# A change to a kernel

A Trainium2 kernel in Tile. Each change is traced through the code before it is run; then its result is given, and at the end why.

## The inputs

From the reference program:

~~~python
D_MODEL = 1024
BATCH = 1
SEQ = 256
DEPTH = 2
GRID_W = 64
CTX_LEN = 256
HEAD_DIM = 64
N_BRANCH = 4
BRANCH_W = 256
MLA_HEADS = 4
MLA_NOPE = 64
MLA_ROPE = 32
MLA_V = 64
MLA_Q_RANK = 256
MLA_KV_RANK = 256
ML_HEADS = 4
ML_HEAD_DIM = 64
ML_CHUNK = 128
WG_HEADS = 4
WG_KV_HEADS = 2
WINDOW = 128
Q_BLOCK = 128
FN_GROUPS = 4
FN_GROUP_W = 64
D_FF = 2816
ROPE_BASE = 10000.0
EPS = 1e-6
IN_SPLITS = (MLA_Q_RANK, MLA_KV_RANK, MLA_ROPE,
             ML_HEADS * ML_HEAD_DIM, ML_HEADS * ML_HEAD_DIM, ML_HEADS * ML_HEAD_DIM, ML_HEADS * ML_HEAD_DIM, 4 * ML_HEADS,
             WG_HEADS * HEAD_DIM, WG_KV_HEADS * HEAD_DIM, WG_KV_HEADS * HEAD_DIM,
             FN_GROUPS * FN_GROUP_W)
D_IN = sum(IN_SPLITS)
kernel_name = "hybrid_dit_mla_mlstm_swa_fnet"
_drawn_inputs = setup_inputs
def setup_inputs(seed: int = 0) -> dict:
    key = jax.random.key(seed)
    ks = jax.random.split(key, 32)
    f32 = jnp.float32
    L, D = DEPTH, D_MODEL
    def nrm(k, shape, scale=1.0):
        return jax.random.normal(k, shape, f32) * scale
    def gain(k, shape):
        return 1.0 + nrm(k, shape, 0.05)
    f_bias = jnp.linspace(3.0, 6.0, ML_HEADS, dtype=f32)
    b_ml_gates = jnp.concatenate([
        nrm(ks[14], (L, ML_HEADS), 0.1),
        f_bias + nrm(ks[15], (L, ML_HEADS), 0.1),
        nrm(ks[16], (L, ML_HEADS), 0.1),
        f_bias + nrm(ks[17], (L, ML_HEADS), 0.1)], axis=-1)
    return {
        "x": nrm(ks[0], (BATCH, SEQ, D)),
        "c": nrm(ks[1], (BATCH, D)),
        "ctx": nrm(ks[2], (BATCH, CTX_LEN, D)),
        "c_ctx": nrm(ks[3], (D,)),
        "w_mod": nrm(ks[4], (L, D, 6 * D), 0.5 * D ** -0.5),
        "b_mod": nrm(ks[5], (L, 6 * D), 0.02),
        "g_pre_mix": gain(ks[6], (L, D)),
        "g_post_mix": gain(ks[7], (L, D)),
        "g_pre_ffn": gain(ks[8], (L, D)),
        "g_post_ffn": gain(ks[9], (L, D)),
        "w_in": nrm(ks[10], (L, D, D_IN), D ** -0.5),
        "g_qa": gain(ks[11], (L, MLA_Q_RANK)),
        "w_uq": nrm(ks[12], (L, MLA_Q_RANK, MLA_HEADS * (MLA_NOPE + MLA_ROPE)), MLA_Q_RANK ** -0.5),
        "g_kva": gain(ks[13], (L, MLA_KV_RANK)),
        "w_ukv": nrm(ks[18], (L, MLA_KV_RANK, MLA_HEADS * (MLA_NOPE + MLA_V)), MLA_KV_RANK ** -0.5),
        "w_ml_conv": nrm(ks[19], (L, 3, 2 * ML_HEADS * ML_HEAD_DIM), 3 ** -0.5),
        "b_ml_gates": b_ml_gates,
        "wg_sink": nrm(ks[20], (L, WG_HEADS), 0.5),
        "w_gate": nrm(ks[21], (L, N_BRANCH, D, D), D ** -0.5),
        "b_gate": nrm(ks[22], (L, N_BRANCH, D), 0.02),
        "w_branch": nrm(ks[23], (L, N_BRANCH, BRANCH_W, D), BRANCH_W ** -0.5),
        "w_out": nrm(ks[24], (L, D, D), D ** -0.5),
        "w_up": nrm(ks[25], (L, D, 2 * D_FF), D ** -0.5),
        "w_ffn_conv": nrm(ks[26], (L, 3, D_FF), 3 ** -0.5),
        "b_ffn_conv": nrm(ks[27], (L, D_FF), 0.02),
        "w_down": nrm(ks[28], (L, D_FF, D), D_FF ** -0.5),
    }
def setup_inputs(seed=0):
    import zlib
    import numpy as np
    out = dict(_drawn_inputs(seed))
    spreads = {}
    factors = {'g_post_ffn': 2.732,
     'g_qa': 8.0,
     'g_kva': 8.0,
     'wg_sink': 8.0,
     'b_gate': 8.0,
     'b_ffn_conv': 7.67}
    for name, (base, spread) in spreads.items():
        noise = np.random.default_rng([zlib.crc32(name.encode()), seed]).standard_normal(out[name].shape)
        drawn = base * np.exp(spread * noise) if base else spread * noise
        out[name] = jnp.asarray(drawn.astype(out[name].dtype))
    for name, factor in factors.items():
        out[name] = (out[name] * factor).astype(out[name].dtype)
    return out
~~~

## The kernel

This version passes the check below. Parts that the changes do not touch are left out, as marked.

~~~python
from contextlib import ExitStack, nullcontext
import numpy as np
import concourse.bass as bass
import concourse.tile as tile
from concourse import mybir
from concourse._compat import with_exitstack
F32 = mybir.dt.float32
F32R = mybir.dt.float32r
BF16 = mybir.dt.bfloat16
I32 = mybir.dt.int32
AF = mybir.ActivationFunctionType
ALU = mybir.AluOpType
AX = mybir.AxisListType
D = 1024
KT = D // 128
SEQ = 256
CTX = 256
T = CTX + SEQ
NT = T // 128
L = 2
D_FF = 2816
NF = D_FF // 128
GRID_W = 64
EPS = 1e-6
BIG = 1e30
MLA_SCALE = 96.0 ** -0.5
WG_SCALE = 0.125
V_BMOD, V_GPRE, V_GPOST, V_GPREF, V_GPOSTF = 0, 48, 56, 64, 72
V_GQA, V_GKVA, V_MLCONV, V_BGATE = 80, 82, 84, 96
V_FCONV, V_FB, V_MLB, V_SINK, V_N = 128, 194, 216, 232, 236
C_ID, C_ONE, C_DFT, C_CC, C_CS = 0, 128, 256, 768, 896
C_WCOS, C_WSIN, C_MCOS, C_MSIN = 1024, 1280, 1536, 1792
C_TU, C_TL, C_K = 2048, 2176, 2304
C_MASK, C_N = 2304, 2816
WMAX = 1024
FG = (8, 7, 7)
NA, NB = 432, 256
KA, KB = 2, 4
AHEAD = 2
# ... lines 40 to 55 left out
    def tables(nf):
        inv = (np.float32(10000.0) ** (-np.arange(nf, dtype=np.float32) / np.float32(nf))).astype(np.float32)
        cos, sin = [], []
        for pos in (row, col):
            a = (inv[:, None] * pos[None, :]).astype(np.float32)
            cos += [np.cos(a.astype(np.float64))] * 2
            sin += [-np.sin(a.astype(np.float64)), np.sin(a.astype(np.float64))]
        return np.concatenate(cos), np.concatenate(sin)
# ... lines 64 to 77 left out
def fm(a):
    return np.swapaxes(a.reshape(a.shape[:-1] + (-1, 128)), -1, -2)
def tiles_fm(w):
    l, k, m = w.shape
    return w.reshape(l, k // 128, 128, m // 128, 128).transpose(0, 3, 2, 1, 4).reshape(l, m // 128, 128, -1)
def pack(x, c, ctx, c_ctx, w_mod, b_mod, g_pre_mix, g_post_mix, g_pre_ffn, g_post_ffn,
         w_in, g_qa, w_uq, g_kva, w_ukv, w_ml_conv, b_ml_gates, wg_sink,
         w_gate, b_gate, w_branch, w_out, w_up, w_ffn_conv, b_ffn_conv, w_down):
    A = {}
# ... lines 87 to 109 left out
        A[n] = t.reshape(L, KT, 128, -1).transpose(0, 2, 1, 3).reshape(L, 128, -1)
# ... lines 111 to 123 left out
    up = tiles_fm(w_up).reshape(L, 2, NF, 128, 1024)
# ... lines 125 to 127 left out
class Net:
    def __init__(self, ctx, tc, A, dbg=None):
        self.tc, self.nc, self.A, self.dbg = tc, tc.nc, A, dbg
        pool = lambda n, **k: ctx.enter_context(tc.tile_pool(name=n, **k))
        self.cp = pool("cp", bufs=1)
        self.wp = pool("wp", bufs=3)
        self.up = pool("up", bufs=16)
        self.hp = pool("hp", bufs=16)
        self.tp = pool("tp", bufs=6)
        self.sp = pool("sp", bufs=3)
        self.dp = pool("dp", bufs=2, space=bass.MemoryType.DRAM)
        self.ps = pool("ps", bufs=4, space=bass.MemoryType.PSUM)
        self.n = 0
    def nm(self, s):
        self.n += 1
        return f"{s}_{self.n}"
    def u(self, shape, dt=F32):
        return self.up.tile([128] + list(shape), dt, tag="u", name=self.nm("u"))
    def t2(self, shape, dt=F32, tag="t2", bufs=None):
        tag = {"kwg": "kr", "P": "pp", "PT": "pp", "ytm": "pp", "dg": "pp", "yt": "pp", "cv": "pp"}.get(tag, tag)
        bufs = {"t2": 8, "rs": 2, "kr": 2, "pp": 5, "tg": 2}[tag]
        return self.tp.tile([128] + list(shape), dt, tag=tag, name=self.nm(tag), bufs=bufs)
    def sm(self, shape, tag, dt=F32, bufs=3):
        return self.sp.tile([128] + list(shape), dt, tag=tag, name=self.nm(tag), bufs=bufs)
    def pg(self, shape):
        return self.ps.tile([128] + list(shape), F32, tag="g", name=self.nm("pg"), bufs=3)
    def pa(self, shape):
        return self.ps.tile([128] + list(shape), F32, tag="a", name=self.nm("pa"), bufs=5)
    def pf(self, shape):
        self.turn = not getattr(self, "turn", False)
        return self.pa(shape) if self.turn else self.pg(shape)
    def weights(self, src, cols, ahead=False):
        nc = self.nc
        st = self.wp.tile([128, WMAX], F32, tag="st", name=self.nm("st"))
        if ahead:
            hi, lo = self.u([WMAX], F32R), self.u([WMAX], F32R)
        else:
            hi = self.wp.tile([128, WMAX], F32R, tag="wh", name=self.nm("wh"))
            lo = self.wp.tile([128, WMAX], F32R, tag="wl", name=self.nm("wl"))
        nc.sync.dma_start(out=st[:, :cols], in_=src)
        held = self.held > 0
        self.held -= 1
        with self.tc.issue_after(self.act) if held else nullcontext():
            nc.scalar.copy(hi[:, :cols], st[:, :cols])
        with self.tc.issue_after(self.res) if held else nullcontext():
            (nc.gpsimd if ahead or held else nc.vector).tensor_tensor(lo[:, :cols], st[:, :cols], hi.bitcast(F32)[:, :cols], op=ALU.subtract)
        return hi, lo
    def mm3_steps(self, out, pairs, n=None):
        mm = self.nc.tensor.matmul
        n = n or len(pairs)
        for i, (ah, al, bh, bl) in enumerate(pairs):
            mm(out, ah, bh, start=i == 0, stop=False)
            mm(out, ah, bl, start=False, stop=False)
            mm(out, al, bh, start=False, stop=i == n - 1)
            yield 3 * bh.shape[-1]
    def mm3(self, out, pairs):
        for _ in self.mm3_steps(out, pairs):
            pass
    def gemm_steps(self, out, w, x, cols, k0=0, m=128, ms=128, off=0):
        wh, wl = w
        pairs = []
        for k, (xh, xl) in enumerate(x):
            s = slice(off + (k0 + k) * ms, off + (k0 + k) * ms + m)
            pairs.append((wh[:, s], wl[:, s], xh[:, cols], xl[:, cols]))
        return self.mm3_steps(out, pairs)
    def gemm(self, *args, **kw):
        for _ in self.gemm_steps(*args, **kw):
            pass
    def fill(self, us):
        self.owed = min(self.owed, 0) + us * 2400
        while self.owed > 0 and self.fillers:
            try:
                self.owed -= next(self.fillers[0])
            except StopIteration:
                self.fillers.pop(0)
    def finish(self, f):
        while f in self.fillers:
            self.fill(1)
        self.owed = 0
    def gemm_tm(self, outs, x, ws, n, kg):
        steps = []
        for tt, out in outs:
            cols = slice(tt * 128, tt * 128 + 128)
            pairs = []
            for k, (xh, xl) in enumerate(x):
                s = slice((k % kg) * n, (k % kg) * n + n)
                pairs.append((k // kg, s, xh[:, cols], xl[:, cols]))
            steps.append(self.mm3_steps(out, ((xh, xl, ws[i][0][:, s], ws[i][1][:, s]) for i, s, xh, xl in pairs), len(pairs)))
        return zip(*steps, strict=True)
    def split(self, hi, lo, src, scale=None):
        nc = self.nc
        if scale is None:
            nc.scalar.copy(hi, src)
            nc.vector.tensor_tensor(lo, src, hi.bitcast(F32), op=ALU.subtract)
        else:
            nc.scalar.activation(hi, src, AF.Copy, scale=scale)
            nc.vector.scalar_tensor_tensor(lo, src, scale, hi.bitcast(F32), op0=ALU.mult, op1=ALU.subtract)
    def stack_q(self, dst, src, cols):
        nc = self.nc
        for i in range(2):
            own, oth = slice(64 * i, 64 * i + 64), slice(64 - 64 * i, 128 - 64 * i)
            nc.scalar.copy(dst[own, i, cols], src[own, cols])
            nc.vector.tensor_tensor(dst[oth, i, cols], src[own, cols], dst.bitcast(F32)[own, i, cols], op=ALU.subtract)
    def stack_k(self, hi, lo, src, cols):
        nc = self.nc
        for i in range(2):
            own, oth = slice(64 * i, 64 * i + 64), slice(64 - 64 * i, 128 - 64 * i)
            nc.scalar.copy(hi[own, i, cols], src[own, cols])
            nc.scalar.copy(hi[oth, i, cols], src[own, cols])
            nc.vector.tensor_tensor(lo[own, cols], src[own, cols], hi.bitcast(F32)[own, i, cols], op=ALU.subtract)
# ... lines 238 to 254 left out
    def spread(self, r):
        n = r.shape[-1]
        ps = self.pa([T])
        for j in range(n):
            self.nc.tensor.transpose(ps[:, j * 128:j * 128 + 128], r[:, j:j + 1].to_broadcast([128, 128]), self.ident)
        return ps[:, :n * 128]
    def sums(self, out, parts, n):
        prev = None
        for j in range(n):
            for i, p in enumerate(parts):
                ins = self.nc.tensor.matmul(out[:, j:j + 1], p[:, j * 128:j * 128 + 128], self.one[:, 0:1], start=i == 0, stop=i == len(parts) - 1)
                if i == 0:
                    self.chain(ins, prev)
            prev = (ins.ins if hasattr(ins, "ins") else ins).name
    def squares(self, tiles, cols):
        nc = self.nc
        w = cols.stop - cols.start
        part = []
        for i in range(0, len(tiles), 2):
            a, b = self.t2([w]), self.t2([w])
            nc.scalar.activation(a, tiles[i][:, cols], AF.Square)
            nc.scalar.activation(b, tiles[i + 1][:, cols], AF.Square)
            nc.vector.tensor_tensor(a, a, b, op=ALU.add)
            part.append(a)
        return part
    def rstd(self, tiles, cols, room):
        n = (cols.stop - cols.start) // 128
        part = self.squares(tiles, cols)
        room()
        ps = self.pa([NT])
        self.sums(ps, part, n)
        v = self.sm([16], "nv", bufs=1)[:, :n]
        self.nc.vector.tensor_scalar(v, ps[:, :n], 1.0 / (128 * len(tiles)), EPS, op0=ALU.mult, op1=ALU.add)
        return self.spread(self.rsqrt(v))
    def new_pair(self):
        return tuple(self.hp.tile([128, T], F32R, tag="h", name=self.nm(n)) for n in ("hh", "hl"))
    def new_h(self):
        return [self.new_pair() for _ in range(KT)]
    def modulate(self, h, m, c0, r, Am, Bm, vector=False):
        nc = self.nc
        oc = slice(c0, T)
        hi, lo = h[m]
        t = self.t2([T])
        nc.vector.tensor_tensor(t[:, oc], self.x[m][:, oc], r, op=ALU.mult)
        for cs, b in self.streams(c0):
            a, s = Am[:, m, b:b + 1], Bm[:, m, b:b + 1]
            nc.scalar.activation(hi[:, cs], t[:, cs], AF.Identity, scale=a, bias=s)
            if vector:
                nc.vector.tensor_scalar(t[:, cs], t[:, cs], a, s, op0=ALU.mult, op1=ALU.add)
            else:
                nc.scalar.activation(t[:, cs], t[:, cs], AF.Identity, scale=a, bias=s)
        nc.vector.tensor_tensor(lo[:, oc], t[:, oc], hi.bitcast(F32)[:, oc], op=ALU.subtract)
    def post_tile(self, src, m, c0, G, more):
        nc = self.nc
        oc = slice(c0, T)
        yg = self.acc[:, m, oc]
        new = [self.t2([T])[:, oc] for _ in range(3 if more else 1)]
        nc.scalar.activation(new[0], src[:, oc], AF.Square)
        for cs, b in self.streams(c0):
            act = nc.scalar.activation(self.acc[:, m, cs], src[:, cs], AF.Identity, scale=G[:, m, b:b + 1])
        if more:
            act = nc.scalar.activation(new[2], yg, AF.Square)
            nc.vector.tensor_tensor(new[1], self.x[m][:, oc], yg, op=ALU.mult)
        if m == 0:
            self.run3 = new
        elif m < KT - 1:
            for a, b in zip(self.run3, new):
                nc.vector.tensor_tensor(a, a, b, op=ALU.add)
        else:
            self.last3 = new
            self.act = getattr(act, "ins", act)
            self.held = 3
    def post_sums(self, parts, first):
        for i, p in parts:
            o = self.s12[32 * i - 32:32 * i] if i else self.s0
            self.nc.tensor.matmul(o[:, :p.shape[-1]], self.one[:, :o.shape[0]], p, start=first, stop=not first)
    def post_runs(self):
        self.s0, self.s12 = self.pa([T]), self.pa([T])
        self.post_sums(enumerate(self.run3), True)
    def fold(self, ps, w):
        p = ps.shape[0]
        tr = self.t2([w])[:p]
        self.nc.vector.transpose(tr, ps[:, :w])
        return tr.rearrange("p (j r) -> p j r", r=32)[:, :, 0]
    def unfold(self, r):
        J = r.shape[-1]
        o = self.t2([T], tag="rs")[:, :32 * J]
        self.nc.vector.transpose(o.rearrange("p (j r) -> p j r", r=32), r.unsqueeze(2).to_broadcast([128, J, 32]))
        return o
    def post_end(self, c0, more):
        nc = self.nc
        w = T - c0
        J = w // 32
        small = lambda t: self.sm([16], t, bufs=1)[:, :J]
        v, p, q, r4 = small("nv"), small("np"), small("nq"), small("nr")
        v2 = self.xms[0:32, c0 // 32:]
        parts = list(enumerate(self.last3))
        self.fill(0.4)
        self.post_sums(parts[:1], False)
        self.post_sums(parts[1:], False)
        self.fill(4)
        with self.tc.manual_schedule(engines={mybir.EngineType.DVE}):
            nc.vector.tensor_scalar(v, self.fold(self.s0, w), 1.0 / D, EPS, op0=ALU.mult, op1=ALU.add)
            if not more:
                return self.unfold(self.rsqrt(v)), None
            s, rb = [], []
            r = self.rsqrt(v, lambda: s.append(self.fold(self.s12[0:64], w)))
            s = s[0]
            nc.vector.tensor_tensor(p[32:64], s[32:64], r[32:64], op=ALU.mult)
            nc.vector.scalar_tensor_tensor(q[0:32], s[0:32], 2.0, p[32:64], op0=ALU.mult, op1=ALU.add)
            nc.vector.tensor_tensor(q[0:32], q[0:32], r[0:32], op=ALU.mult)
            nc.vector.scalar_tensor_tensor(v2, q[0:32], 1.0 / D, v2, op0=ALU.mult, op1=ALU.add)
            r2 = self.rsqrt(v2, lambda: rb.append(self.unfold(r)))
            for i in range(4):
                nc.vector.tensor_copy(r4[32 * i:32 * i + 32], r2)
            rx = self.unfold(r4)
        return rb[0], rx
    def residual(self, m, c0, rb, eng=None):
        eng = eng or self.nc.vector
        oc = slice(c0, T)
        t = self.t2([T])
        eng.tensor_tensor(t[:, oc], self.acc[:, m, oc], rb, op=ALU.mult)
        ins = eng.tensor_tensor(self.x[m][:, oc], self.x[m][:, oc], t[:, oc], op=ALU.add)
        if m == 0:
            self.res = getattr(ins, "ins", ins)
    def streams(self, c0):
        return [(slice(s, s + 256), 1 if s == 0 else 0) for s in (0, 256) if s >= c0]
    def new_pair(self):
        return tuple(self.hp.tile([128, T], F32R, tag="h", name=self.nm(n)) for n in ("hh", "hl"))
    def new_h(self):
        return [self.new_pair() for _ in range(KT)]
    def load_x(self, c0, queue=None):
        nc = self.nc
        self.x = []
        for m in range(0, KT, 2):
            t = self.u([2, T])
            (queue or nc.gpsimd).dma_start(out=t[:, :, c0:], in_=self.xd[:, m:m + 2, c0:])
            self.x += [t[:, 0], t[:, 1]]
    def start(self):
        nc, A = self.nc, self.A
        self.k = self.cp.tile([128, C_K], F32, tag="k", name="k")
        self.vec = [self.cp.tile([128, V_N], F32, tag=f"vec{l}", name=f"vec{l}") for l in range(L)]
        cin = self.cp.tile([128, 16], F32, tag="cin", name="cin")
        self.xms = self.cp.tile([128, T // 32], F32, tag="xms", name="xms")
        self.cs = self.cp.tile([128, KT, 32], F32, tag="cs", name="cs")
        nc.sync.dma_start(out=cin, in_=A["c"])
        nc.sync.dma_start(out=self.vec[0], in_=A["vecs"][0])
        nc.sync.dma_start(out=self.k[:, :256], in_=A["consts"][:, :256])
        self.xd = A["x"]
        self.load_x(0, nc.sync)
        nc.vector.memset(self.cs, 0.0)
        nc.scalar.activation(self.cs[:, :, 0:2], cin.rearrange("p (k t) -> p k t", t=2), AF.Silu)
        self.one = self.k[:, C_ONE:C_ONE + 128]
        self.ident = self.k[:, C_ID:C_ID + 128]
    def start2(self):
        nc, A = self.nc, self.A
        nc.sync.dma_start(out=self.k[:, 256:], in_=A["consts"][:, 256:C_K])
        wm = self.t2([T])
        nc.sync.dma_start(out=wm, in_=A["consts"][:, C_MASK:C_MASK + 512])
        for l in range(1, L):
            nc.sync.dma_start(out=self.vec[l], in_=A["vecs"][l])
        self.sel = self.cp.tile([128, 8], F32R, tag="sel", name="sel")
        nc.gpsimd.memset(self.sel.bitcast(F32), 0.0)
        for i in range(3):
            nc.vector.tensor_copy(self.sel[32 * i:32 * i + 8], self.ident[0:8, 0:8])
        self.idb = self.cp.tile([128, 128], BF16, tag="idb", name="idb")
        self.masks = self.cp.tile([128, 4, 128], BF16, tag="masks", name="masks")
        nc.vector.tensor_copy(self.idb, self.ident)
        nc.vector.tensor_copy(self.masks, wm.rearrange("p (a b) -> p a b", a=4))
    def kc(self, o, n, p=slice(0, 128)):
        return self.k[p, o:o + n]
    def mod_rounds(self, l, rounds, first, rest, pre):
        nc = self.nc
        if rounds[0] == 0:
            self.mods[l] = self.cp.tile([128, 48, 2], F32, tag=f"mod{l}", name=f"mod{l}")
        mods = self.mods[l]
        steps = [(r, k) for r in rounds for k in range(KT)]
        loaded = []
        def load(r, k, queue):
            st = self.u([4, 256])
            queue.dma_start(out=st, in_=self.A["wmod"][l, r, k].rearrange("p (g n) -> p g n", g=4))
            loaded.append(st)
        for rk in steps[:pre]:
            load(*rk, first)
        yield 0
        b = self.vec[l][:, V_BMOD:V_BMOD + 48].unsqueeze(2).to_broadcast([128, 48, 2])
        for i, (r, k) in enumerate(steps):
            if i + pre < len(steps):
                load(*steps[i + pre], rest)
            if k == 0:
                ps = self.pa([256])
            st = loaded.pop(0)
            for g in range(4):
                nc.tensor.matmul(ps[32 * g:32 * g + 32], self.cs[:, k], st[:, g], start=k == 0, stop=k == KT - 1)
            if k == KT - 1:
                tr = self.t2([256], tag="kr")
                nc.vector.transpose(tr, ps)
                src = tr.rearrange("p (t c) -> p t c", c=32)[:, :, 0:2]
                if r < 2:
                    src = src.rearrange("p (s m) t -> p s m t", s=2)
                    for s in range(2):
                        o = slice(8 * s + 4 * r, 8 * s + 4 * r + 4)
                        nc.vector.tensor_tensor(mods[:, o], src[:, s], b[:, o], op=ALU.add)
                else:
                    o = slice(8 * r, 8 * r + 8)
                    nc.vector.tensor_tensor(mods[:, o], src, b[:, o], op=ALU.add)
            yield 1200
    def gain(self, l, seg, vcol, plus_one, name, ms=(0, KT), o=None):
        nc = self.nc
        if o is None:
            o = self.cp.tile([128, KT, 2], F32, tag=f"{name}{l}", name=f"{name}{l}")
        n = ms[1] - ms[0]
        g = self.vec[l][:, vcol + ms[0]:vcol + ms[1]].unsqueeze(2).to_broadcast([128, n, 2])
        src = self.mods[l][:, seg * 8 + ms[0]:seg * 8 + ms[1]]
        dst = o[:, ms[0]:ms[1]]
        if plus_one:
            nc.vector.scalar_tensor_tensor(dst, src, 1.0, g, op0=ALU.add, op1=ALU.mult)
        else:
            nc.vector.tensor_tensor(dst, src, g, op=ALU.mult)
        return o
    def shift(self, l, seg):
        return self.mods[l][:, seg * 8:seg * 8 + 8]
    def rope(self, dst, src, cos, sin, perm):
        nc = self.nc
        n = dst.shape[0]
        b = dst.base_partition() if hasattr(dst, "base_partition") else None
        w = dst.shape[-1]
        full = self.t2([w])
        t = full[self.rows]
        nc.vector.stream_shuffle(t, src, perm)
        nc.vector.tensor_tensor(t, t, sin, op=ALU.mult)
        nc.vector.tensor_tensor(dst, src, cos, op=ALU.mult)
        nc.vector.tensor_tensor(dst, dst, t, op=ALU.add)
    def win(self, l, t, h, cols):
        w = self.weights(self.A["win"][l, t], 1024)
        ps = self.pg([T])
        self.gemm(ps[:, cols], w, h, cols)
        return ps
    def win_steps(self, l, t, h, cols):
        w = self.weights(self.A["win"][l, t], 1024)
        ps = self.pg([T])
        yield from self.gemm_steps(ps[:, cols], w, h, cols)
        return ps
    def tm_weights(self, l, i, ahead=False):
        name, n, kg, i = ("wta", NA, KA, i) if i < 4 else ("wtb", NB, KB, i - 4)
        return self.weights(self.A[name][l][:, kg * i * n:kg * (i + 1) * n], kg * n, ahead)
    def tm_start(self, h):
        self.tm = [self.pf([T]) for _ in range(NT)]
        self.tm_steps = self.gemm_tm([(tt, ps[:, :NA]) for tt, ps in enumerate(self.tm)], h, self.wtm, NA, KA)
    def token_major(self, l, h, c0):
        nc = self.nc
        self.vml = self.u([NT, 4, 65])
        self.vwg = self.cp.tile([128, NT, 2, 65], F32, tag="vwg", name=self.nm("vwg"))
        self.gt = self.cp.tile([128, NT, 16], F32, tag="gt", name=self.nm("gt"))
# ... lines 509 to 513 left out
        for _ in self.tm_steps:
            pass
        for tt, ps in enumerate(self.tm):
# ... lines 517 to 526 left out
    def newy(self):
        return self.u([2, T], F32R), self.u([2, T], F32R)
# ... lines 529 to 533 left out
        for si, (cs, _) in enumerate(self.streams(c0)):
# ... lines 535 to 556 left out
    def chain(self, ins, prev):
        if prev is not None:
            self.tc.add_manual_dep(ins.ins if hasattr(ins, "ins") else ins, prev, mybir.DependencyInfo(
                mybir.DependencyClass.NoSync, mybir.DependencyReason.DATA), reason="one accumulation at a time in a bank")
    def pv(self, O, j, lhs, rhs, prev):
        n = len(lhs)
        for i in range(n):
            ins = self.nc.tensor.matmul(O[:, j], lhs[i], rhs[i], start=i == 0, stop=i == n - 1)
            if i == 0:
                self.chain(ins, prev)
        return (ins.ins if hasattr(ins, "ins") else ins).name
    def to_fm(self, ytm, tt, y, mul=None):
        nc = self.nc
        yh, yl = y
        cs = slice(tt * 128, tt * 128 + 128)
        ps = self.pa([2, 128])
        for f in range(2):
            nc.tensor.transpose(ps[:, f], ytm[:, f * 128:f * 128 + 128], self.ident)
        if mul is not None:
            t = self.t2([2, 128])
            nc.vector.tensor_tensor(t, ps, mul[:, :, cs], op=ALU.mult)
            ps = t
        self.split(yh[:, :, cs], yl[:, :, cs], ps)
    def attend(self, tts, score, v_of, scale, y, room, sinks=None, masks=None):
        nc = self.nc
        tiles = {}
        def scores(tt, h):
            n = T if tt >= 2 else CTX
            S = self.pa([T])
# ... lines 586 to 598 left out
            P = self.t2([T], tag="P")
# ... lines 600 to 605 left out
        def turn(tt, h, S, P):
            n = T if tt >= 2 else CTX
            for j in range(n // 128):
                nc.tensor.transpose(S[:, j * 128:j * 128 + 128], P[:, j * 128:j * 128 + 128], self.ident)
            PT = self.t2([T], tag="PT")
            if h % 2:
                nc.scalar.copy(PT[:, :n], S[:, :n])
            else:
                nc.vector.tensor_copy(PT[:, :n], S[:, :n])
            return PT
# ... lines 616 to 637 left out
        for it in items + [None] * 3:
# ... lines 639 to 649 left out
            a = new
    def normed(self, l, src, cols, g, r):
        hi, lo = self.newy()
        for i in range(2):
            self.nc.vector.scalar_tensor_tensor(src[:, i, cols], src[:, i, cols], self.vec[l][:, g + i:g + i + 1], r, op0=ALU.mult, op1=ALU.mult)
            self.split(hi[:, i, cols], lo[:, i, cols], src[:, i, cols])
        return [(hi[:, i], lo[:, i]) for i in range(2)]
    def mla(self, l, h, c0):
        nc = self.nc
        allc = slice(0, T)
        oc = slice(c0, T)
        vec = self.vec[l]
# ... lines 662 to 665 left out
        def queries():
            for i in range(2):
                ps = self.win(l, i, h, oc)
                nc.scalar.copy(cq[:, i, oc], ps[:, oc])
# ... lines 670 to 680 left out
        kr = self.t2([T], tag="kr")[0:96]
# ... lines 682 to 685 left out
        K = [self.u([2, T]) for _ in range(2)]
        V = self.u([NT, 4, 65])
# ... lines 688 to 704 left out
        Q = [self.u([2, T]) for _ in range(2)]
# ... lines 706 to 716 left out
        room = (1.5, 1.5) if c0 == 0 else (1.2, 1.2)
# ... lines 718 to 721 left out
    def window_qk(self, l, h, c0):
        nc = self.nc
        allc, oc = slice(0, T), slice(c0, T)
# ... lines 725 to 727 left out
        def roped(ps, c0):
            t = self.t2([T])
            if c0 == 0:
                nc.scalar.copy(t[:, :CTX], ps[:, :CTX])
            self.rope(t[:, CTX:], ps[:, CTX:], cos, sin, perm)
            return t
        KH, KL = self.u([2, T], F32R), self.t2([T], F32R, tag="kwg")
        ps = yield from self.win_steps(l, 12, h, allc)
        self.stack_k(KH, KL, roped(ps, 0), allc)
        Q = [self.u([2, T], F32R) for _ in range(2)]
# ... lines 738 to 741 left out
    def window(self, l, h, c0):
        nc = self.nc
        Q, KH, KL = self.wqk
# ... lines 745 to 749 left out
        room = (1.5, 1.5) if c0 == 0 else (1.2, 1.2)
# ... lines 751 to 754 left out
    def conv3(self, dst, ps, segs, w, bias=None):
        nc = self.nc
        kw = {} if bias is None else {"bias": bias}
        cs = slice(segs[0].start, segs[-1].stop)
        n = len(segs)
        nc.scalar.activation(dst[:, cs], ps[:, cs], AF.Identity, scale=w[1], **kw)
        d = dst[:, cs].rearrange("p (s t) -> p s t", s=n)
        p = ps[:, cs].rearrange("p (s t) -> p s t", s=n)
        nc.vector.scalar_tensor_tensor(d[:, :, 1:], p[:, :, :255], w[0], d[:, :, 1:], op0=ALU.mult, op1=ALU.add)
        nc.vector.scalar_tensor_tensor(d[:, :, :255], p[:, :, 1:], w[2], d[:, :, :255], op0=ALU.mult, op1=ALU.add)
    def mlstm_gates(self, l):
        nc = self.nc
        sm = lambda tag: self.cp.tile([128, NT, 8], F32, tag=tag, name=self.nm(tag))
# ... lines 768 to 779 left out
        steps = [
            (pc[:, 0], tu, lf[:, :, 0:4]),
            (pc[:, 0, 1:4], one, bc(0, 0, 3)),
            (pc[:, 0, 2:4], one, bc(1, 0, 2)),
            (pc[:, 0, 3:4], one, bc(2, 0, 1)),
            (pc[:, 1], tl, lf[:, :, 4:8]),
# ... lines 786 to 806 left out
        MM = self.u([2, T])
        M = [MM[0:8, d] for d in range(2)]
# ... lines 809 to 820 left out
        P = self.u([2, T], F32R)
# ... lines 822 to 829 left out
        E = sm("gE")
        nc.scalar.activation(E, m, AF.Exp, scale=-1.0)
        return b, P, E
    def mlstm_qk(self, l, h, c0):
# ... lines 834 to 836 left out
        Q, KH, KL = [], [], None
        segs_q = [cs for cs, _ in self.streams(c0)]
        segs_k = [cs for cs, _ in self.streams(0)]
        for i in range(4):
# ... lines 841 to 848 left out
            if i == 2:
                KL = self.u([2, T], F32R)
# ... lines 851 to 858 left out
    def mlstm_og(self, l, h, c0):
        nc = self.nc
        oc = slice(c0, T)
        og = self.og = self.u([2, T])
        for i in range(2):
            ps = yield from self.win_steps(l, 8 + i, h, oc)
            nc.scalar.activation(og[:, i, oc], ps[:, oc], AF.Tanh, scale=0.5)
            nc.vector.tensor_scalar(og[:, i, oc], og[:, i, oc], 0.5, 0.5, op0=ALU.mult, op1=ALU.add)
    def mlstm(self, l, h, c0):
        nc = self.nc
        allc, oc = slice(0, T), slice(c0, T)
# ... lines 870 to 874 left out
        def wcols(W, d, j, a, c):
            o = 256 * (j // 2)
            return W[d][j // 2][:, j % 2, a * 128 - o:c * 128 - o]
        def decays(hd):
            W = [[self.u([2, T])] for _ in range(2)]
# ... lines 880 to 925 left out
        def values(hd, W):
            parts = []
            for d in range(2):
                O = self.pa([NT, 65])
# ... lines 930 to 950 left out
        Q, KH, KL = self.mlqk
        room = (4.0, 0.5, 2.0) if ctx_out else (2.0, 0.5, 1.0)
        self.fill(3)
        W = decays(0)
        for hd in range(4):
# ... lines 956 to 959 left out
            if hd < 3:
                W = decays(hd + 1)
# ... lines 962 to 968 left out
        return y
    def merge(self, l, s, h, y, c0, first):
        nc = self.nc
        oc = slice(c0, T)
# ... lines 973 to 990 left out
    def mixer(self, l, h, c0):
        nc = self.nc
        oc = slice(c0, T)
        self.acc = self.cp.tile([128, KT, T], F32, tag="acc", name=self.nm("acc"))
        self.hb = self.sm([32], "hb")
        nc.vector.tensor_scalar(self.hb, self.vec[l][:, V_BGATE:V_BGATE + 32], 0.5, None, op0=ALU.mult)
        self.token_major(l, h, c0)
        yf, ya = self.mla(l, h, c0)
        self.fillers += [self.mlstm_og(l, h, c0), self.merge(l, 0, h, ya, c0, False)]
        ym = self.mlstm(l, h, c0)
        self.fillers.append(self.merge(l, 1, h, ym, c0, False))
        yw = self.window(l, h, c0)
        self.fillers.append(self.merge(l, 2, h, yw, c0, False))
        self.finish(self.fillers[-1])
        if self.dbg:
            for n, y in (("yf", yf), ("ya", ya), ("ym", ym), ("yw", yw)):
                for i, p in enumerate("hl"):
                    self.dbg(f"{n}{p}{l}", y[i].bitcast(F32)[:, :, oc])
        al = []
        for m in range(KT):
            a = self.new_pair()
            self.split(a[0][:, oc], a[1][:, oc], self.acc[:, m, oc], scale=0.5)
            al.append(a)
        return al
    def project(self, l, al, c0, G):
        oc = slice(c0, T)
        self.ahead = [[None, None] for _ in range(AHEAD)]
        for m in range(KT):
            w = self.weights(self.A["wout"][l, m], 1024)
            i = KT - 2 - 2 * AHEAD
            if i <= m < KT - 2:
                self.ahead[(m - i) // 2][(m - i) % 2] = self.weights(self.A["wup"][l, (m - i) // 2, (m - i) % 2], 1024, True)
            ps = self.pf([T])
            for k, _ in enumerate(self.gemm_steps(ps[:, oc], w, al, oc)):
                if m == KT - 1 and k == KT - 2:
                    self.post_runs()
            self.post_tile(ps, m, c0, G, True)
    def ffn_up(self, l, h, j, g, segs):
        nc = self.nc
        vec = self.vec[l]
        oc = slice(segs[0].start, segs[-1].stop)
        if j == 0:
            self.first = [[self.pf([T]) for _ in w] for w in self.ahead]
            steps = [self.gemm_steps(p[:, oc], w, h, oc) for ps, ws in zip(self.first, self.ahead) for p, w in zip(ps, ws)]
            for _ in zip(*steps, strict=True):
                self.fill(0.5)
# ... lines 1037 to 1051 left out
    def ffn(self, l, h, c0, more):
        nc = self.nc
        oc = slice(c0, T)
        segs = [cs for cs, _ in self.streams(c0)]
        self.acc = self.cp.tile([128, KT, T], F32, tag="acc", name=self.nm("acc"))
        j0 = 0
        for n in FG:
            g = []
            for j in range(j0, j0 + n):
                g.append(self.u([2, T], F32R))
                self.ffn_up(l, h, j, g[-1], segs)
                if j == AHEAD - 1 and self.fillers:
                    self.finish(self.fillers[-1])
            if j0 == 0:
                G = self.gain(l, 5, V_GPOSTF, False, "G2")
            if j0 + n == NF:
                self.load_x(c0)
            for m in range(KT):
                ps = self.pf([T])
                w = self.weights(self.A["wdn"][l, m][:, 128 * j0:128 * (j0 + n)], 128 * n)
                for k, _ in enumerate(self.gemm_steps(ps[:, oc], w, [(t[:, 0], t[:, 1]) for t in g], oc)):
                    if j0 + n == NF and m == KT - 1 and k == n - 2:
                        self.post_runs()
                y = self.acc[:, m]
                if j0 == 0:
                    nc.scalar.copy(y[:, oc], ps[:, oc])
                else:
                    nc.vector.tensor_tensor(y[:, oc], y[:, oc], ps[:, oc], op=ALU.add)
                if j0 + n == NF:
                    self.post_tile(y, m, c0, G, more)
            j0 += n
    def between(self, n=1):
        for _ in range(n):
            while self.queue:
                try:
                    next(self.queue[0])
                    break
                except StopIteration:
                    self.queue.pop(0)
    def run(self):
        nc = self.nc
        self.start()
        self.queue, self.fillers, self.owed, self.held, self.mods = [], [], 0, 0, {}
        part = self.squares(self.x, slice(0, T))
        ps = self.pa([T])
        for i, p in enumerate(part):
            nc.tensor.matmul(ps, self.one, p, start=i == 0, stop=i == len(part) - 1)
        nc.vector.tensor_scalar(self.xms, self.fold(ps, T), 1.0 / D, EPS, op0=ALU.mult, op1=ALU.add)
        rb = self.unfold(self.rsqrt(self.xms))
        h = self.new_h()
        A = None
        self.wtm = []
        mod = self.mod_rounds(0, (0, 1), nc.sync, nc.sync, 8)
        next(mod)
        for r in range(2):
            for k in range(KT):
                next(mod)
                if r == 1 and 3 < k:
                    next(self.tm_steps)
            ms = (4 * r, 4 * r + 4)
            A, B = self.gain(0, 1, V_GPRE, True, "A1", ms, A), self.shift(0, 0)
            self.wtm += [self.tm_weights(0, i, i >= 3) for i in ((0, 1), (2, 3, 4))[r]]
            for m in range(*ms):
                self.modulate(h, m, 0, rb, A, B, True)
            if r == 0:
                self.tm_start(h)
        self.start2()
        self.queue = [self.mod_rounds(0, (2, 3, 4, 5), nc.gpsimd, nc.gpsimd, 1)]
        for l in range(L):
            last = l == L - 1
            c0 = CTX if last else 0
            if self.dbg:
                for k in range(KT):
                    self.dbg(f"hh{l}_{k}", h[k][0].bitcast(F32))
            al = self.mixer(l, h, c0)
            while self.queue:
                self.between()
            self.fillers = [self.mod_rounds(1, (4, 5) if last else (0, 1), nc.gpsimd, nc.sync, 8)]
            G = self.gain(l, 2, V_GPOST, False, "G1")
            self.load_x(c0)
            next(self.fillers[0])
            self.project(l, al, c0, G)
            h = self.new_h()
            rb, rx = self.post_end(c0, True)
            if last:
                self.fill(0.49 * KT)
            A, B = self.gain(l, 4, V_GPREF, True, "A2"), self.shift(l, 3)
            self.xd = self.dp.tile([128, KT, T], F32, tag="xd", name=self.nm("xd"))
            for m in range(KT):
                self.residual(m, c0, rb, nc.gpsimd if m == 0 else None)
                nc.gpsimd.dma_start(out=self.xd[:, m, c0:], in_=self.x[m][:, c0:])
                self.modulate(h, m, c0, rx, A, B)
            self.ffn(l, h, c0, not last)
            if not last:
                self.wtm = [self.tm_weights(l + 1, i, True) for i in range(2)]
                self.fillers = [self.mod_rounds(1, (2, 3), nc.gpsimd, nc.sync, 8)]
            rb, rx = self.post_end(c0, not last)
            if not last:
                A, B = self.gain(l + 1, 1, V_GPRE, True, "A1"), self.shift(l + 1, 0)
                h = self.new_h()
            self.xd = self.dp.tile([128, KT, T], F32, tag="xd", name=self.nm("xd"))
            for m in range(KT):
                self.residual(m, c0, rb, nc.gpsimd if m == 0 and not last else None)
                if last:
                    nc.sync.dma_start(out=self.A["out"][m], in_=self.x[m][:, CTX:])
                else:
                    nc.gpsimd.dma_start(out=self.xd[:, m, CTX:], in_=self.x[m][:, CTX:])
                    self.modulate(h, m, c0, rx, A, B)
                    if m == 0:
                        self.wtm += [self.tm_weights(l + 1, i) for i in (2, 3, 4)]
            if not last:
                self.tm_start(h)
                for _ in range(KT):
                    next(self.tm_steps)
                    self.fill(0.5)
                self.finish(self.fillers[-1] if self.fillers else None)
@with_exitstack
def tile_net(ctx: ExitStack, tc: tile.TileContext, A, dbg=None):
    with tc.manual_schedule(engines={mybir.EngineType.PE}):
        Net(ctx, tc, A, dbg).run()
def kernel(**inputs):
    import concourse.bacc as bacc
    from concourse.bass_utils import run_bass_kernel_spmd
    arrays = pack(**{k: np.asarray(v) for k, v in inputs.items()})
    nc = bacc.Bacc("TRN2", target_bir_lowering=False, num_devices=1)
    A = {k: nc.dram_tensor(k, v.shape, mybir.dt.from_np(v.dtype), kind="ExternalInput").ap() for k, v in arrays.items()}
    A["out"] = nc.dram_tensor("out", (KT, 128, SEQ), F32, kind="ExternalOutput").ap()
    with tile.TileContext(nc) as tc:
        tile_net(tc, A)
    r = run_bass_kernel_spmd(nc, [arrays], core_ids=[0])
    out = r.results[0]["out"]
    return np.ascontiguousarray(out.reshape(D, SEQ).T[None])
~~~

## The check

Each version is built for the chip and then run in the instruction-level simulator with its race detector on. The run must end, and the outputs must be finite and agree with the reference within bounds. A version can fail by a data race, a semaphore race, a deadlock, NaN or inf, wrong values, a read of memory that it has not written, or a refusal by the build. The simulator fills memory that was never written with NaN and refuses most reads of bytes that still belong to an earlier tile. Tile gives a tile its slot at its first write; tiles of one tag take their slots in the order in which the code first writes them, while other ready work may be reordered; a deadlock over slots is found when the kernel is built.

## Change 1, to the kernel above

~~~diff
--- before.py
+++ after.py
@@ -295,7 +295,7 @@
         oc = slice(c0, T)
         hi, lo = h[m]
         t = self.t2([T])
-        nc.vector.tensor_tensor(t[:, oc], self.x[m][:, oc], r, op=ALU.mult)
+        nc.vector.tensor_tensor(t[:, oc], self.x[m], r, op=ALU.mult)
         for cs, b in self.streams(c0):
             a, s = Am[:, m, b:b + 1], Bm[:, m, b:b + 1]
             nc.scalar.activation(hi[:, cs], t[:, cs], AF.Identity, scale=a, bias=s)
@@ -314,7 +314,7 @@
             act = nc.scalar.activation(self.acc[:, m, cs], src[:, cs], AF.Identity, scale=G[:, m, b:b + 1])
         if more:
             act = nc.scalar.activation(new[2], yg, AF.Square)
-            nc.vector.tensor_tensor(new[1], self.x[m][:, oc], yg, op=ALU.mult)
+            nc.vector.tensor_tensor(new[1], self.x[m], yg, op=ALU.mult)
         if m == 0:
             self.run3 = new
         elif m < KT - 1:
@@ -374,7 +374,7 @@
         oc = slice(c0, T)
         t = self.t2([T])
         eng.tensor_tensor(t[:, oc], self.acc[:, m, oc], rb, op=ALU.mult)
-        ins = eng.tensor_tensor(self.x[m][:, oc], self.x[m][:, oc], t[:, oc], op=ALU.add)
+        ins = eng.tensor_tensor(self.x[m], self.x[m], t[:, oc], op=ALU.add)
         if m == 0:
             self.res = getattr(ins, "ins", ins)
     def streams(self, c0):
@@ -386,10 +386,11 @@
     def load_x(self, c0, queue=None):
         nc = self.nc
         self.x = []
-        for m in range(0, KT, 2):
-            t = self.u([2, T])
-            (queue or nc.gpsimd).dma_start(out=t[:, :, c0:], in_=self.xd[:, m:m + 2, c0:])
-            self.x += [t[:, 0], t[:, 1]]
+        n = 2 * T // (T - c0)
+        for m in range(0, KT, n):
+            t = self.u([n, T - c0])
+            (queue or nc.gpsimd).dma_start(out=t, in_=self.xd[:, m:m + n, c0:])
+            self.x += [t[:, i] for i in range(n)]
     def start(self):
         nc, A = self.nc, self.A
         self.k = self.cp.tile([128, C_K], F32, tag="k", name="k")
@@ -423,42 +424,44 @@
         nc.vector.tensor_copy(self.masks, wm.rearrange("p (a b) -> p a b", a=4))
     def kc(self, o, n, p=slice(0, 128)):
         return self.k[p, o:o + n]
-    def mod_rounds(self, l, rounds, first, rest, pre):
+    def mod_rounds(self, l, rounds, queue):
         nc = self.nc
         if rounds[0] == 0:
             self.mods[l] = self.cp.tile([128, 48, 2], F32, tag=f"mod{l}", name=f"mod{l}")
         mods = self.mods[l]
-        steps = [(r, k) for r in rounds for k in range(KT)]
+        todo = [(r, k) for r in rounds for k in range(KT)]
         loaded = []
-        def load(r, k, queue):
-            st = self.u([4, 256])
-            queue.dma_start(out=st, in_=self.A["wmod"][l, r, k].rearrange("p (g n) -> p g n", g=4))
-            loaded.append(st)
-        for rk in steps[:pre]:
-            load(*rk, first)
-        yield 0
-        b = self.vec[l][:, V_BMOD:V_BMOD + 48].unsqueeze(2).to_broadcast([128, 48, 2])
-        for i, (r, k) in enumerate(steps):
-            if i + pre < len(steps):
-                load(*steps[i + pre], rest)
-            if k == 0:
-                ps = self.pa([256])
-            st = loaded.pop(0)
-            for g in range(4):
-                nc.tensor.matmul(ps[32 * g:32 * g + 32], self.cs[:, k], st[:, g], start=k == 0, stop=k == KT - 1)
-            if k == KT - 1:
-                tr = self.t2([256], tag="kr")
-                nc.vector.transpose(tr, ps)
-                src = tr.rearrange("p (t c) -> p t c", c=32)[:, :, 0:2]
-                if r < 2:
-                    src = src.rearrange("p (s m) t -> p s m t", s=2)
-                    for s in range(2):
-                        o = slice(8 * s + 4 * r, 8 * s + 4 * r + 4)
-                        nc.vector.tensor_tensor(mods[:, o], src[:, s], b[:, o], op=ALU.add)
-                else:
-                    o = slice(8 * r, 8 * r + 8)
-                    nc.vector.tensor_tensor(mods[:, o], src, b[:, o], op=ALU.add)
-            yield 1200
+        def load():
+            if todo:
+                r, k = todo.pop(0)
+                st = self.u([4, 256])
+                queue.dma_start(out=st, in_=self.A["wmod"][l, r, k].rearrange("p (g n) -> p g n", g=4))
+                loaded.append((r, k, st))
+        def steps():
+            b = self.vec[l][:, V_BMOD:V_BMOD + 48].unsqueeze(2).to_broadcast([128, 48, 2])
+            while loaded or todo:
+                if not loaded:
+                    load()
+                r, k, st = loaded.pop(0)
+                if k == 0:
+                    ps = self.pa([256])
+                for g in range(4):
+                    nc.tensor.matmul(ps[32 * g:32 * g + 32], self.cs[:, k], st[:, g], start=k == 0, stop=k == KT - 1)
+                if k == KT - 1:
+                    tr = self.t2([256], tag="kr")
+                    nc.vector.transpose(tr, ps)
+                    src = tr.rearrange("p (t c) -> p t c", c=32)[:, :, 0:2]
+                    if r < 2:
+                        src = src.rearrange("p (s m) t -> p s m t", s=2)
+                        for s in range(2):
+                            o = slice(8 * s + 4 * r, 8 * s + 4 * r + 4)
+                            nc.vector.tensor_tensor(mods[:, o], src[:, s], b[:, o], op=ALU.add)
+                    else:
+                        o = slice(8 * r, 8 * r + 8)
+                        nc.vector.tensor_tensor(mods[:, o], src, b[:, o], op=ALU.add)
+                load()
+                yield 1200
+        return steps(), load
     def gain(self, l, seg, vcol, plus_one, name, ms=(0, KT), o=None):
         nc = self.nc
         if o is None:
@@ -1012,11 +1015,14 @@
             self.split(a[0][:, oc], a[1][:, oc], self.acc[:, m, oc], scale=0.5)
             al.append(a)
         return al
-    def project(self, l, al, c0, G):
+    def project(self, l, al, c0, G, load):
         oc = slice(c0, T)
+        room = 4 if c0 == 0 else 6
         self.ahead = [[None, None] for _ in range(AHEAD)]
         for m in range(KT):
             w = self.weights(self.A["wout"][l, m], 1024)
+            if m >= KT - room:
+                load()
             i = KT - 2 - 2 * AHEAD
             if i <= m < KT - 2:
                 self.ahead[(m - i) // 2][(m - i) % 2] = self.weights(self.A["wup"][l, (m - i) // 2, (m - i) % 2], 1024, True)
@@ -1101,8 +1107,9 @@
         h = self.new_h()
         A = None
         self.wtm = []
-        mod = self.mod_rounds(0, (0, 1), nc.sync, nc.sync, 8)
-        next(mod)
+        mod, load = self.mod_rounds(0, (0, 1), nc.sync)
+        for _ in range(8):
+            load()
         for r in range(2):
             for k in range(KT):
                 next(mod)
@@ -1116,7 +1123,8 @@
             if r == 0:
                 self.tm_start(h)
         self.start2()
-        self.queue = [self.mod_rounds(0, (2, 3, 4, 5), nc.gpsimd, nc.gpsimd, 1)]
+        mod, load = self.mod_rounds(0, (2, 3, 4, 5), nc.gpsimd)
+        self.queue = [mod]
         for l in range(L):
             last = l == L - 1
             c0 = CTX if last else 0
@@ -1126,45 +1134,53 @@
             al = self.mixer(l, h, c0)
             while self.queue:
                 self.between()
-            self.fillers = [self.mod_rounds(1, (4, 5) if last else (0, 1), nc.gpsimd, nc.sync, 8)]
-            G = self.gain(l, 2, V_GPOST, False, "G1")
-            self.load_x(c0)
-            next(self.fillers[0])
-            self.project(l, al, c0, G)
+            mod, load = self.mod_rounds(1, (4, 5) if last else (0, 1), nc.sync)
+            self.fillers = [mod]
+            with self.tc.manual_schedule(engines={mybir.EngineType.SP}):
+                h = self.channel(l, al, c0, load)
+    def channel(self, l, al, c0, load):
+        nc = self.nc
+        last = l == L - 1
+        G = self.gain(l, 2, V_GPOST, False, "G1")
+        self.load_x(c0)
+        self.project(l, al, c0, G, load)
+        h = self.new_h()
+        rb, rx = self.post_end(c0, True)
+        if last:
+            self.fill(0.49 * KT)
+        A, B = self.gain(l, 4, V_GPREF, True, "A2"), self.shift(l, 3)
+        self.xd = self.dp.tile([128, KT, T], F32, tag="xd", name=self.nm("xd"))
+        for m in range(KT):
+            self.residual(m, c0, rb, nc.gpsimd if m == 0 else None)
+            nc.gpsimd.dma_start(out=self.xd[:, m, c0:], in_=self.x[m])
+            self.modulate(h, m, c0, rx, A, B)
+        self.ffn(l, h, c0, not last)
+        if not last:
+            self.wtm = [self.tm_weights(l + 1, i, True) for i in range(2)]
+            mod, load = self.mod_rounds(1, (2, 3), nc.sync)
+            self.fillers = [mod]
+            load()
+        rb, rx = self.post_end(c0, not last)
+        if not last:
+            A, B = self.gain(l + 1, 1, V_GPRE, True, "A1"), self.shift(l + 1, 0)
             h = self.new_h()
-            rb, rx = self.post_end(c0, True)
+        self.xd = self.dp.tile([128, KT, T], F32, tag="xd", name=self.nm("xd"))
+        for m in range(KT):
+            self.residual(m, c0, rb, nc.gpsimd if m == 0 and not last else None)
             if last:
-                self.fill(0.49 * KT)
-            A, B = self.gain(l, 4, V_GPREF, True, "A2"), self.shift(l, 3)
-            self.xd = self.dp.tile([128, KT, T], F32, tag="xd", name=self.nm("xd"))
-            for m in range(KT):
-                self.residual(m, c0, rb, nc.gpsimd if m == 0 else None)
-                nc.gpsimd.dma_start(out=self.xd[:, m, c0:], in_=self.x[m][:, c0:])
+                nc.sync.dma_start(out=self.A["out"][m], in_=self.x[m])
+            else:
+                nc.gpsimd.dma_start(out=self.xd[:, m, CTX:], in_=self.x[m][:, CTX:])
                 self.modulate(h, m, c0, rx, A, B)
-            self.ffn(l, h, c0, not last)
-            if not last:
-                self.wtm = [self.tm_weights(l + 1, i, True) for i in range(2)]
-                self.fillers = [self.mod_rounds(1, (2, 3), nc.gpsimd, nc.sync, 8)]
-            rb, rx = self.post_end(c0, not last)
-            if not last:
-                A, B = self.gain(l + 1, 1, V_GPRE, True, "A1"), self.shift(l + 1, 0)
-                h = self.new_h()
-            self.xd = self.dp.tile([128, KT, T], F32, tag="xd", name=self.nm("xd"))
-            for m in range(KT):
-                self.residual(m, c0, rb, nc.gpsimd if m == 0 and not last else None)
-                if last:
-                    nc.sync.dma_start(out=self.A["out"][m], in_=self.x[m][:, CTX:])
-                else:
-                    nc.gpsimd.dma_start(out=self.xd[:, m, CTX:], in_=self.x[m][:, CTX:])
-                    self.modulate(h, m, c0, rx, A, B)
-                    if m == 0:
-                        self.wtm += [self.tm_weights(l + 1, i) for i in (2, 3, 4)]
-            if not last:
-                self.tm_start(h)
-                for _ in range(KT):
-                    next(self.tm_steps)
-                    self.fill(0.5)
-                self.finish(self.fillers[-1] if self.fillers else None)
+                if m == 0:
+                    self.wtm += [self.tm_weights(l + 1, i) for i in (2, 3, 4)]
+        if not last:
+            self.tm_start(h)
+            for _ in range(KT):
+                next(self.tm_steps)
+                self.fill(0.5)
+            self.finish(self.fillers[-1] if self.fillers else None)
+        return h
 @with_exitstack
 def tile_net(ctx: ExitStack, tc: tile.TileContext, A, dbg=None):
     with tc.manual_schedule(engines={mybir.EngineType.PE}):
~~~

### Trace

1. Hunks, in order.
 - `modulate`, `post_tile`, `residual`: `self.x[m][:, oc]` becomes `self.x[m]`. Shapes only.
 - `load_x`: tag `u` tiles become `[n, T - c0]`, with n = 2T/(T-c0).
 - `mod_rounds`: a generator with prefetch becomes a pair `steps(), load`. It touches tag `u`, PSUM tag `a`, tag `kr` and `mods[l]`.
 - `project`: takes `load` and calls it for `m >= KT - room`.
 - `run`: new call forms; the loop's second half moves into `channel`, under `manual_schedule` of SP. Mod loads there move from gpsimd/sync to sync.

2. Shapes of x. With c0 = 0, n = 1024/512 = 2, so tiles are `[2, 512]`, m = 0, 2, 4, 6: 4 slots, and each `x[m]` is 512 wide. With c0 = 256, n = 4, so tiles are `[4, 256]`, m = 0, 4: 2 slots, and `x[m]` is 256 wide. Both tiles hold 4096 bytes per partition, as `u([4, 256])` does. The DMA pairs `t` = [128, 4, 256] with `xd[:, m:m+4, 256:]`, which matches.

3. Does every user of x agree with that width? In `modulate` and `residual` the partners `t[:, oc]`, `r` and `rb` are T - c0 wide. `post_tile` pairs it with `yg = self.acc[:, m, oc]`. Startup uses `load_x(0)` with `squares(self.x, slice(0, T))`, so 512. At the end of layer 0, `self.x[m][:, CTX:]` is taken from a c0 = 0 tile and gives 256 columns. In layer 1 the output store is `A["out"][m]`, 256 wide, from a 256-wide `x[m]`. The mid-layer store writes `xd[:, m, c0:]` from `x[m]`: 512 in layer 0, 256 in layer 1. All match.

4. Is every DRAM column that is read also written? Layer 0 reads the input, writes xd whole and reads it whole in `ffn`. Its second xd gets only columns 256 to 511, and layer 1's `load_x(256)` reads only those. Layer 1's next xd is likewise written and read from 256. No unwritten byte is read.

5. Mod rounds at startup. Eight `load()` calls fill (0,0) to (0,7). The first `next(mod)` pops (0,0), allocates `ps`, does 4 matmuls, then loads (1,0). Trip 8 (k = 7) transposes and adds into `mods`. Trip 16 pops (1,7); its `load()` finds `todo` empty. There are 16 calls of `next(mod)` and 16 yields, so no StopIteration escapes. FIFO order pairs each tile with its own r, k. `mods[0]` is now set when the function is called, before any step or `gain`.

6. The queue in layer 0's mixer, rounds 2 to 5. Formerly the first `next` only loaded and yielded 0; now it computes as well, so each step comes one call earlier. After a step one tile is held, as before; within a step one is held instead of two. The `kr` tile and the PSUM tile thus shift by one call, not in number. The callers of `between` lie in left-out lines. The drain `while self.queue: self.between()` finishes all 32 steps before `gain(l, 2, ...)`. The exact neighbours in tag `kr` cannot be read here.

7. Slots of `u` in `project`, layer 0. There are 4 x tiles. `i = 8 - 2 - 4 = 2`, so m = 2..5 takes four ahead weights with hi and lo: 8. `room = 4` loads at m = 4..7: 4. The sum is 16, equal to `bufs=16`. Layer 1: 2 + 8 + 6 (m = 2..7) = 16. Holding that many needs no consumer that comes later on PE.

8. Can SP's fixed order close a cycle with these slots? SP at m = 4 in layer 0: wout4, mod load, wup. The first writes in `u` come in that code order: mod tile, then hi by `nc.scalar.copy`, then lo by gpsimd. The mod load at m = 5 may wait for hi and lo of m = 4, whose `st` transfer is already ahead on SP. The `st` slots (3) are freed by that copy and subtract; `wh`/`wl` slots are freed by `gemm_steps` matmuls earlier on PE. Nothing waits on a later SP transfer.

9. Fills in `post_end`. `fill(0.4)` gives 960: one step. `fill(4)` starts at -240, gives 9360: eight steps. Each step's `load()` needs a slot just freed by its own matmuls, and PE runs those before the sums, without needing x's release or h. The first extra load is the 17th `u` tile in layer 0; it takes the slot of (0,0), freed by that step's matmuls. Loads 5 to 13 follow in the same way.

10. The remaining 7 steps in layer 0. `ffn_up` at j = 0 runs 8 inner steps with `fill(0.5)` = 1200 units each; `finish` at `j == AHEAD - 1` drains the generator. SP then has mod loads before wup of j = 2. Those loads wait on matmuls that need the ahead weights and h, none of which comes from later SP work. x is released by the residual and its store on the gpsimd queue, outside SP's order.

11. Layer 1, rounds (4, 5): 9 steps in `post_end`, then `fill(0.49 * KT)` gives 9168 for the last 7. That reaches StopIteration and pops the generator. `gain(l, 4, ...)` then reads finished columns. Segment 3 came from rounds (2, 3) in layer 0, segments 0 and 1 from (0, 1) there. Every read of `mods[1]` follows its write.

12. End of layer 0. Last group: 7 g tiles, then 4 x, 4 for two ahead `tm_weights`, 1 mod tile: 16. The former 8 prefetched tiles are now 1. `post_end` runs 9 steps; `tm_start` is followed by 8 fills for the other 7. The three `tm_weights` at m = 0 come on SP after the mod loads in `post_end`, whose slots come back from PE matmuls: the last group's down projection, then the mod steps. Those matmuls precede the token-major ones on PE. `self.res` is set by `residual(m=0)` before the held weight of index 2. No cycle.

13. Is ordering lost because transfers moved to SP? The Trainium skill's DMA page says completion is not FIFO per issuing engine, so queue order is no substitute for the waits. The slots and data are tile accesses, for which Tile emits the waits; the edit adds no hand-made wait and drops none. The output stores on SP wait for each residual, and nothing later on SP feeds those residuals.

14. Names and scope. `channel` defines `nc`, `last`, `G`, `h`; `load` is passed in; it returns `h`, which the next mixer uses. The SP block nests inside the PE block, and `post_end` nests DVE inside it; nesting was already used with PE and DVE. `load` inside `steps` is the sibling closure, and `ps` is local and set at k == 0.

15. Weighing. Shapes, counts and DRAM coverage close. The riskiest new access is the mod load in `project` at exactly 16 slots with SP in order; `room = 4 if c0 == 0 else 6` fits it to the slots, and `loaded.pop(0)` with its matmuls frees them before the next `load()`. What stays open is the one-call shift of the queue in unseen mixer lines, where a slot deadlock is possible but not indicated. The forecast is a pass.

Verdict before the run: it passes the check (chance of passing: 83 in 100).

### Result

The version passed the check.

## Why change 1 passed

A near version deadlocked:

~~~text
DeadlockException: Deadlock detected!
Tile u_913_4402 (needed by I-4405, InstTensorCopy from kernel.py::171) is waiting for a slot of tag 'u' of pool 'up' (bufs=16); all of that tag's slots are held by u_855_4150, u_856_4152, u_857_4154, u_858_4156, u_862_4164, u_870_4205, u_878_4249, u_880_4252, u_881_4253, u_889_4299, u_891_4302, u_892_4303, u_900_4349, u_902_4352, u_903_4353, u_911_4399.
If the tiles on a line above must be live at the same time, raise bufs= for their tag or give some of them another tag.
  line 1192, in kernel: with tile.TileContext(nc) as tc:
~~~

From that version to this one (the hunks that bear on the fault; 5 others are left out):

~~~diff
--- before.py
+++ after.py
@@ -387,8 +387,9 @@
         nc = self.nc
         self.x = []
-        for m in range(0, KT, 2):
-            t = self.u([2, T])
-            (queue or nc.gpsimd).dma_start(out=t[:, :, c0:], in_=self.xd[:, m:m + 2, c0:])
-            self.x += [t[:, 0], t[:, 1]]
+        n = 2 * T // (T - c0)
+        for m in range(0, KT, n):
+            t = self.u([n, T - c0])
+            (queue or nc.gpsimd).dma_start(out=t, in_=self.xd[:, m:m + n, c0:])
+            self.x += [t[:, i] for i in range(n)]
     def start(self):
         nc, A = self.nc, self.A
@@ -1017,8 +1018,10 @@
     def project(self, l, al, c0, G, load):
         oc = slice(c0, T)
+        room = 4 if c0 == 0 else 6
         self.ahead = [[None, None] for _ in range(AHEAD)]
         for m in range(KT):
             w = self.weights(self.A["wout"][l, m], 1024)
-            load()
+            if m >= KT - room:
+                load()
             i = KT - 2 - 2 * AHEAD
             if i <= m < KT - 2:
~~~

The place that could break most easily is tag `u` in `project`, where no slot comes back until later work on PE. The x tiles live until the store and the `modulate` that follow `residual`, the ahead weights until `ffn_up`, and the mod tiles until the matmuls that `fill(0.4)` first starts in `post_end`.

Three lines keep the sum at `bufs=16`. `room = 4 if c0 == 0 else 6` with `if m >= KT - room:` limits the mod loads, and `n = 2 * T // (T - c0)` halves the x tiles in layer 1. Layer 0 holds 4 + 8 + 4 = 16; layer 1 holds 2 + 8 + 6 = 16.

The near version called `load()` on every trip and kept 4 x tiles, so it needed 4 + 8 + 8 = 20. The message shows this: four consecutive names (`u_855_4150` to `u_858_4156`) fit x, six single names fit the mod loads of m = 0 to 5, and three pairs fit the ahead weights of m = 2 to 4. `u_913_4402` is then the hi tile of m = 5, the seventeenth. A likely cycle: the mod load of m = 6 queues behind it for `u`, and under SP's fixed order wout of m = 7 stays behind that load. PE needs that weight before it reaches the mod matmuls. The message does not name the layer; layer 0, built first, is likely.

On a chip. No chip run of this version is shown, and a pass in the simulator leaves that open.

The trace in hindsight. The forecast was right. Step 7 decided it, with 16 slots in both layers, and step 8 followed the SP order.

Step 9 is false in "PE runs those before the sums": `fill(0.4)` runs one step before `post_sums`, and `fill(4)` issues the other eight after both calls. Step 10 is false in "`finish` at `j == AHEAD - 1` drains the generator": `owed` enters at -240, seven fills take the last seven steps, the eighth meets StopIteration and pops it, and `self.fillers` is then empty. Step 10 also leaves out `modulate`, which reads `self.x[m]` after the residual and so must finish before that slot is free. None of these changes the slot sum.

Step 6 rested on left-out mixer lines; the result settles the doubt in step 15 about a deadlock from the shifted queue. The left-out part of `ffn_up` also lay behind steps 10 and 12.

To carry over. When a change adds prefetch to a shared tag while a queue's order is fixed, add up for each layer the tiles live before the first release, and compare that sum with `bufs`. Then check whether the release depends on a transfer queued behind the waiting load.
